# A change to a kernel

A Trainium2 kernel in raw Bass. Each change is traced through the code before it is run; then its result is given, and at the end why.

## The inputs

From the reference program:

~~~python
D_MODEL = 1024
BATCH = 1
SEQ = 256
DEPTH = 1
EPS = 1e-5
HYENA_WIDTH = D_MODEL // 2
SHORT_CONV = 3
FILTER_EMB_DIM = 17
FILTER_BANDS = (FILTER_EMB_DIM - 1) // 2
FILTER_HIDDEN = 64
DECAY_TARGET = 1e-2
FAST_DECAY_PCT = 0.3
SLOW_DECAY_PCT = 1.5
ATTN_HEADS = 4
ATTN_HEAD_DIM = 64
ATTN_V_DIM = 2 * ATTN_HEAD_DIM
ATTN_WIDTH = ATTN_HEADS * ATTN_V_DIM
Q_BLOCK = 128
N_BRANCHES = 2
IN_COLS = 3 * HYENA_WIDTH + 3 * ATTN_WIDTH + N_BRANCHES * D_MODEL
N_EXPERTS = 32
TOP_K = 4
D_EXPERT = D_MODEL
SWIGLU_LIMIT = 7.0
SWIGLU_ALPHA = 1.702
EXPERT_BLOCK = 256
kernel_name = "hybrid_hyena_diffattn_moe_adaln"
~~~

The reference program's inputs, by name, type and shape:

~~~text
x: float32 [1, 256, 1024]
c: float32 [1, 1024]
w_ada: float32 [1, 1024, 6144]
b_ada: float32 [1, 6144]
norm_mix_g: float32 [1, 1024]
w_in: float32 [1, 1024, 5120]
b_in: float32 [1, 5120]
hy_conv_w: float32 [1, 3, 1536]
hy_conv_b: float32 [1, 1536]
filt_w1: float32 [1, 17, 64]
filt_b1: float32 [1, 64]
filt_w2: float32 [1, 64, 64]
filt_b2: float32 [1, 64]
filt_w3: float32 [1, 64, 64]
filt_b3: float32 [1, 64]
filt_w4: float32 [1, 64, 1024]
filt_freq: float32 [1, 64]
hy_d_skip: float32 [1, 512]
lambda_qk: float32 [1, 4, 64]
attn_subln_g: float32 [1, 128]
w_hy_out: float32 [1, 512, 1024]
w_attn_out: float32 [1, 512, 1024]
w_mix_out: float32 [1, 1024, 1024]
norm_ffn_g: float32 [1, 1024]
w_router: float32 [1, 1024, 32]
b_router: float32 [1, 32]
w_gate_up: float32 [1, 32, 1024, 2048]
b_gate_up: float32 [1, 32, 2048]
w_down: float32 [1, 32, 1024, 1024]
b_down: float32 [1, 32, 1024]
final_norm_g: float32 [1024]
~~~

## The kernel

This version passes the check below. Parts that the changes do not touch are left out, as marked.

~~~python
import math
from contextlib import ExitStack
import concourse.bass as bass
from concourse import mybir
F32 = mybir.dt.float32
I32 = mybir.dt.int32
U32 = mybir.dt.uint32
ALU = mybir.AluOpType
ACT = mybir.ActivationFunctionType
AX = mybir.AxisListType
P = 128
D = 1024
L = 256
TT = L // P
KD = D // P
HW = 512
CT = HW // P
HEADS = 4
E = 32
# ... lines 20 to 22 left out
ITEMS = 48
EXTRA = ITEMS - E
EPS = 1e-5
LAM_INIT = 0.2
SLOPES = [2.0 ** (-8.0 * (h + 1) / HEADS) for h in range(HEADS)]
# ... lines 28 to 38 stand in the diff
    f = np.arange(L)
    ang = 2.0 * np.pi * np.outer(t, f) / (2 * L)
    dft = np.concatenate([np.cos(ang), np.sin(ang)], axis=1)
    dft[:, L] = np.cos(np.pi * t)
    wt = np.full(2 * L, 2.0)
    wt[0] = wt[L] = 1.0
    inv = (dft * wt[None, :] / (2 * L)).T
    tl = np.linspace(0.0, 1.0, L, dtype=np.float32)[:, None]
    w = (np.float32(2.0 * math.pi) * np.arange(L, dtype=np.float32)[:, None] / np.float32(L)).astype(np.float32)
    fr = np.linspace(1e-4, 7, 8, dtype=np.float32)[None, :]
# ... lines 49 to 56 stand in the diff
    put("ident", np.eye(P))
    put("tri", (r[:, None] < r[None, :]).astype(np.float32))
    put("iota", r[None, :])
    put("ones", 1.0)
    put("lane", r[:, None])
    put("lane32", r[:, None] % E)
    put("odd", 1 + 2 * np.arange(8)[None, :])
    put("quad", (r[:, None] % E == np.arange(E)[None, :]).astype(np.float32))
    put("item", np.arange(ITEMS)[None, :])
# ... lines 66 to 73 stand in the diff
        top = [0]
        def region(name, words):
            regions[name] = (top[0], words)
            top[0] += words
        for name, words in (
                ("ring", 24576), ("dft", 1024), ("inv", 1024), ("qm", 2048), ("ur", 12 * 258), ("uc", 3072),
                ("kf", 2560), ("x", 2048), ("adr", 1536), ("on", 512), ("xn", 2048), ("ht", 2048),
                ("kt", 1024), ("ve", 1024), ("sc", 1024), ("at", 512), ("ab", 512),
                ("g1b", 1024), ("g2b", 1024), ("gub", 1024),
                ("tab", TABW), ("prm", 128), ("prmT", 128), ("lam", 256), ("bv", 512), ("br", 32),
                ("cs", 256), ("mask", 128), ("actT2", 512), ("modc", 48), ("tiny", 1040)):
# ... lines 85 to 87 left out
        ps = ctx.enter_context(nc.psum_tensor("ps", [P, 8, 512], F32))
        def at(name, off=0, words=None):
            o, w = regions[name]
            words = w - off if words is None else words
            assert off + words <= w, name
            return arena[:, o + off:o + off + words]
        def tab(name):
            o, w = TAB[name]
            return at("tab", o, w)
# ... lines 97 to 99 left out
        ident, tri, iota, ones, lane = tab("ident"), tab("tri"), tab("iota"), tab("ones"), tab("lane32")
        dist = tab("dist").rearrange("p (q k) -> p q k", q=TT)
        ring = [at("ring", 4096 * s, 4096) for s in range(6)]
# ... lines 103 to 106 left out
        xn = at("xn").rearrange("p (t d) -> p t d", t=TT)
        gate_hy = at("xn").rearrange("p (c t) -> p c t", c=KD)
        hT = at("ht").rearrange("p (k t) -> p k t", k=KD)
# ... lines 110 to 112 left out
        merged = at("ht").rearrange("p (c t) -> p c t", c=KD)
        ucv = at("uc").rearrange("p (c t) -> p c t", c=12)
        x0T, x1T, vT = ucv[:, 0:4], ucv[:, 4:8], ucv[:, 8:12]
        y_hyT, y_atT = x0T, x1T
        gate_at = [ucv[:, 8 + i, :] if i < 4 else at("ur", 2048 + 256 * (i - 4), 256) for i in range(KD)]
        w4 = at("ur", 0, 1024)
# ... lines 119 to 125 stand in the diff
        dft = at("dft").rearrange("p (t f) -> p t f", t=TT)
        inv = at("inv").rearrange("p (f t) -> p f t", f=4)
        qT = at("qm", 0, 1024).rearrange("p (h t) -> p h t", h=HEADS)
        kT = at("kt").rearrange("p (h t) -> p h t", h=HEADS)
        ve = at("ve").rearrange("p (t e) -> p t e", t=TT)
        sc = [at("sc", 512 * j, 512).rearrange("p (c k) -> p c k", c=2) for j in range(2)]
        flat = [at("sc", 512 * j, 512) for j in range(2)]
        ab = [at("ab", 256 * j, 256) for j in range(2)]
        aT = [at("at", 256 * j, 256).rearrange("p (k q) -> p k q", k=TT) for j in range(2)]
# ... lines 135 to 141 stand in the diff
        modc = at("modc").rearrange("p (g q j) -> p g q j", g=3, q=4)
        gate1B, gate2B = at("g1b"), at("g2b")
        gs2 = lambda k: modc[:, 2, k // 4, k % 4:k % 4 + 1]
        sh2 = lambda k: modc[:, 1, 2 + k // 4, k % 4:k % 4 + 1]
        x1 = at("xn").rearrange("p (t d) -> p t d", t=TT)
# ... lines 147 to 152 left out
        ss, rs, ss4 = tiny(2), tiny(2), tiny(4)
        lamcol, lam2, negm, sums, rinv, rlam = tiny(1), tiny(2), tiny(4), tiny(4), tiny(4), tiny(2)
# ... lines 155 to 161 left out
        which = tiny(8).rearrange("p (k t) -> p k t", k=TOPK)
# ... lines 163 to 170 left out
        ef = tiny(ITEMS)
        ohI = tiny(ITEMS + 2)
# ... lines 173 to 180 left out
        mixed_gate, squares = tab("dist"), at("kf", 2024, 512)
        GT = oh_words
        hTp = at("ht", 0, 1024).rearrange("p (k s) -> p k s", k=KD)
# ... lines 184 to 187 left out
        actT = tab("dist").rearrange("p (j s) -> p j s", j=4)
# ... lines 189 to 191 left out
        mask = at("mask").rearrange("p (i s) -> p i s", i=2)
        fin = at("xn").rearrange("p (t d) -> p t d", t=TT)
        zT = at("sc", 0, 256)
# ... lines 195 to 208 stand in the diff
            u_ps u_sb v_sb vT_rdy vt_ps vt_sb V_ps Y_rdy yT_ps yhy_rdy lam_a lam_e
            s_ps s_sb negm_rdy exp_done a_rdy aT_ps aT_sb o_ps o_sq on_rdy oT_ps oT_sb
            rb_ps rb_sb pj_ps pj_sb gat_rdy mix_ps x1_rdy out0_done x1_sq  x1T_ps bc_sb x1T_dve x1T_act exc_sb
            log_ps top_rdy top_exp m_rdy rank_ps cnt_ps cnt_sb ex_ps g_all gt_ps gt_sb tables sel0_rdy m01_rdy ga0_act ga0_dve
# ... lines 213 to 215 left out
        S = {n: sem(n) for n in names}
        s_front = [sem(f"front_in{j}") for j in range(6)]
# ... lines 218 to 230 left out
        def sig(eng, ins, name, value):
            ins.then_inc(S[name], 1)
            eng.wait_ge(S[name], value)
        w_ada, w_in = a["w_ada"], a["w_in"]
        ada_after = {1: (1, 0), 3: (1, 1), 4: (2, 0), 5: (2, 1)}
        blocks = [("ada", 0, j) for j in range(4)]
        for j in range(6):
            blocks.append(("in", j, 0))
            if j in ada_after:
                g, pair = ada_after[j]
# ... lines 241 to 252 stand in the diff
                return a["w_attn_out"][0].rearrange("(k p) n -> p k n", p=P)
            rows = a["w_mix_out"][0, 512 * i:512 * (i + 1), :]
            return rows.rearrange("(k p) (h n) -> h p k n", p=P, h=2) if i else rows.rearrange("(k p) n -> p k n", p=P)
        def block_view(b):
            kind = b[0]
            if b == ("mix", 1, 0):
                return ring[where[b] % 6].rearrange("p (h k n) -> p h k n", h=2, k=4)
            k = {"ada": 2, "in": 8, "hy": 4, "att": 4, "mix": 4}[kind]
# ... lines 261 to 266 stand in the diff
        NS = len(slots)
        A0, DA, B0, DB, PAIR = 0, NJ, NJ + NC, 2 * NJ + NC, 2 * (NJ + NC)
# ... lines 269 to 271 left out
        uses_before = [sum(n % NS == k for n in range(PAIR * FIXED)) for k in range(NS)]
# ... lines 273 to 282 left out
        fgB = slots[fixed_slot[1]][:, 0:D]
# ... lines 284 to 286 left out
        def _(sp):
            def wait_used(b):
                kind, i, j = b
                if kind == "ada":
                    sp.wait_ge(S["ada_used"], 4 * i + j + 1)
                elif kind == "in":
                    sp.wait_ge(S["u_ps"], 2 * i + 2)
                elif kind == "mix":
# ... lines 295 to 323 stand in the diff
                    .rearrange("o p n -> p (o n)")
                sp.dma_start(dst, src).then_inc(landed, 16)
            def down(place_, expert, c):
                dst, landed, _ = place_
                src = w_dn[expert, c] if isinstance(expert, int) else w_dn[bass.ds(expert, 1), c]\
                    .rearrange("o p n -> p (o n)")
                sp.dma_start(dst, src).then_inc(landed, 16)
# ... lines 331 to 343 left out
            sp.wait_ge(S["pj_sb"], KD)
# ... lines 345 to 348 left out
            dst, landed, _ = place(0, B0 + 3)
            sp.wait_ge(S["mix_ps"], 3)
            sp.dma_start(dst[:, 0:2048], w_gu[1, 3][:, 0:2048]).then_inc(landed, 16)
            wait_used(blocks[-1])
            sp.dma_start(dst[:, 2048:4096], w_gu[1, 3][:, 2048:4096]).then_inc(landed, 16)
# ... lines 354 to 389 left out
            first_again, landed, _ = place(0, DB + 1)
# ... lines 391 to 396 left out
            sp.wait_ge(S["tables"], 2)
            n_pairs = sp.value_load(table_i[0:1, 48:49], min_val=E // 2, max_val=ITEMS // 2)
            with sp.Fori(FIXED, n_pairs) as p:
                looped_pair(p, expert_of(p * 2), expert_of(p * 2 + 1))
            q = sp.value_load(table_i[0:1, 49:50], min_val=E // 2 - 1, max_val=ITEMS // 2 - 1)
            sp.wait_ge(S["consumed"], used(q, NJ))
            sp.dma_start(fgB, a["final_norm_g"][:].partition_broadcast(P)).then_inc(S["fg_in"], 16)
            for n, h in enumerate((1, 0)):
                sp.wait_ge(S["fin_rdy"], n + 1)
                sp.dma_start(out[0, P:2 * P, 512 * h:512 * (h + 1)], fin[:, 1, 512 * h:512 * (h + 1)])\
                    .then_inc(S["out_done"], 16)
            sp.wait_ge(S["out0_done"], 16 * 2)
# ... lines 409 to 415 stand in the diff
            nc.gpsimd.memset(uraw[:, :, 257:258], 0.0).then_inc(S["pad_zero"], 1)
        @block.tensor
        def _(pe):
            mm = pe.matmul
# ... lines 420 to 446 stand in the diff
                for q in range(4):
                    last = mm(ps[32 * q:32 * q + 32, b, :], ones[:, 0:32], w[:, 0, q * 512:(q + 1) * 512],
                              start=(pair == 0), stop=(pair == 1))
                last.then_inc(S["ada_used"], 2)
            def ada_cols(g, b):
# ... lines 452 to 494 stand in the diff
                if n >= 3:
                    m = n - 3
                    if m in (10, 11):
                        pe.wait_ge(S["v_sb"], m - 9)
                    else:
                        pe.wait_ge(S["u_sb"], m + 1 if m < 10 else m - 1)
                b = n % 3
                if blk == 5:
                    for k in range(KD):
                        last = mm(bank(b), hT[:, k, half * P:(half + 1) * P], w[:, k, :],
                                  start=(k == 0), stop=(k == KD - 1))
# ... lines 506 to 519 stand in the diff
                    ada_pair(g, 5 + g, pair)
            pe.wait_ge(S["vT_rdy"], 1)
            for t in range(TT):
                for c in range(CT):
                    last = pe.transpose(bank(3 + t, 128, c * 128), vT[:, c, t * P:(t + 1) * P], ident)
                last.then_inc(S["vt_ps"], 1)
            unit(12)
            pe.wait_ge(S["vt_sb"], 2)
            unit(13)
            pe.wait_ge(S["ada1_sb"], 1)
            pe.wait_ge(S["ada2_sb"], 1)
            for f in range(4):
                for t in range(TT):
                    last = mm(bank(4 + f), dft[:, t, f * P:(f + 1) * P], vtc[:, t, :],
# ... lines 534 to 550 left out
            pe.wait_ge(S["inv_in"], 16)
# ... lines 552 to 570 left out
            def attention_gate(i):
                m = i // 2
                if i % 2 == 0:
                    if m == 1:
                        pe.wait_ge(S["mc_sb"], 3)
# ... lines 576 to 586 left out
            def router_bias():
                pe.wait_ge(S["mc_sb"], 3)
                pe.wait_ge(S["wr_in"], 16)
# ... lines 590 to 596 left out
            ada_cols(1, 1).then_inc(S["mc_ps"], 1)
            pe.wait_ge(S["ada2_sb"], 2)
            ada_cols(2, 2).then_inc(S["mc_ps"], 1)
# ... lines 600 to 638 left out
            mix = [front_in(("mix", i, 0)) for i in range(2)]
# ... lines 640 to 671 left out
            residual_turned(0, range(KD)).then_inc(S["x1T_ps"], 1)
# ... lines 673 to 685 left out
            residual_turned(1, range(4, KD)).then_inc(S["x1T_ps"], 1)
            router(0, range(4, KD)).then_inc(S["log_ps"], 1)
# ... lines 688 to 690 left out
            router(1, range(4, KD)).then_inc(S["log_ps"], 1)
# ... lines 692 to 721 left out
            def expert_sums():
                pe.wait_ge(S["cnt_sb"], 2)
                mm(bank(1, 48, 384), cntT2[0:E, :], tri[0:E, 0:48], start=True, stop=True).then_inc(S["ex_ps"], 1)
# ... lines 725 to 879 left out
            pe.wait_ge(S["tables"], 2)
            n_pairs = pe.value_load(table_i[0:1, 48:49], min_val=E // 2, max_val=ITEMS // 2)
# ... lines 882 to 888 left out
                scattered(t, h, True).then_inc(S["sc_part"], 1)
        @block.scalar
# ... lines 891 to 926 stand in the diff
            act.dma_start(at("br"), a["b_router"][0].partition_broadcast(P)).then_inc(S["br_in"], 16)
            act.dma_start(inv, a["t_inv"].rearrange("(f p) t -> p f t", p=P)).then_inc(S["inv_in"], 16)
# ... lines 929 to 944 stand in the diff
                    src = ps[:, n % 3, c * 256:(c + 1) * 256]
                    i = 2 * n + c
                    if n < 6:
                        last = A(uraw[:, i, 1:257], src, ACT.Identity, bias=col(C_BHY + i))
                    elif n < 8:
                        h = i - 12
                        last = A(qT[:, h, :], src, ACT.Identity, bias=col(C_BQ + h))
                    elif n < 10:
                        last = A(kT[:, i - 16, :], src, ACT.Identity, bias=col(C_BK + i - 16))
                    else:
                        last = A(gate_hy[:, i - 24, :], src, ACT.Sigmoid, bias=col(C_BG + i - 24))
                last.then_inc(S["u_sb"], 1)
            act.wait_ge(S["pad_zero"], 2)
            for n in range(10):
                evacuate(n)
            for t in range(TT):
                act.wait_ge(S["vt_ps"], t + 1)
                A(vtc[:, t, :], ps[:, 3 + t, :], ACT.Copy).then_inc(S["vt_sb"], 1)
# ... lines 963 to 971 left out
            for j in range(2 * HEADS):
                act.wait_ge(S["negm_rdy"], j + 1)
                for c in range(2):
                    last = A(sc[j % 2][:, c, :], sc[j % 2][:, c, :], ACT.Exp, scale=0.125,
                             bias=negm[:, 2 * (j % 2) + c:2 * (j % 2) + c + 1],
# ... lines 977 to 981 left out
                if j % 2:
# ... lines 983 to 986 left out
                    for c in range(2):
                        last = A(gate_at[2 * m + c], ps[:, m % 3, c * 256:(c + 1) * 256], ACT.Identity,
                                 bias=col(C_BG + 8 + 2 * m + c))
                    last.then_inc(S["u_sb"], 1)
                if j in (4, 7):
# ... lines 992 to 995 left out
                    A(at("bv"), ps[:, 6 + t, :], ACT.Square).then_inc(S["o_sq"], 1)
            for n, g in enumerate((at("uc", 2048, 1024), at("ur", 2048, 1024))):
                act.wait_ge(S["u_sb"], 16 + 2 * n)
                A(g, g, ACT.Sigmoid).then_inc(S["gat_rdy"], 1)
# ... lines 1000 to 1010 left out
            def columns_in(t, half):
                act.wait_ge(S["x1T_ps"], 1 + t + half * t)
                A(hT[:, 4 * half:4 * half + 4, t * P:(t + 1) * P],
                  ps[:, 5, :].rearrange("p (k t) -> p k t", k=4), ACT.Copy).then_inc(S["x1T_act"], 1)
# ... lines 1015 to 1027 left out
            A(gexp, gexp, ACT.Exp).then_inc(S["top_exp"], 1)
            def sigmoid(i):
                act.wait_ge(S["g_rdy"], i + 1)
                A(s_sb, g_sb, ACT.Sigmoid, scale=1.702).then_inc(S["sig_rdy"], 1)
            def act_copy(i, dst=actT):
                act.wait_ge(S["tr_done"], i + 1)
                A(dst.rearrange("p j s -> p (j s)"), ps[:, 7, :], ACT.Copy).then_inc(S["actT_rdy"], 1)
            def gathered_half(p, half):
                act.wait_ge(S["ga_done"], p * 2 + (half + 3))
                for kk in range(4):
                    k = 4 * half + kk
                    last = A(hTp[:, k, :], ps[:, 7 - half, kk * P:(kk + 1) * P], ACT.Identity,
                             scale=gs2(k), bias=sh2(k))
# ... lines 1041 to 1044 left out
            def pair_of(p):
# ... lines 1046 to 1048 left out
                if isinstance(p, int) and p == 0:
                    act.wait_ge(S["gt_ps"], 1)
                    A(GT[64:64 + E, :], ps[0:E, 6, 0:256], ACT.Copy).then_inc(S["gt_sb"], 1)
# ... lines 1052 to 1062 left out
            act.wait_ge(S["tables"], 2)
# ... lines 1064 to 1079 left out
        def _(v):
# ... lines 1081 to 1093 left out
            def rstd_start(dst, src, n):
                w = dst.shape[1]
                m = nwt[:, 0:w]
                step(V.tensor_scalar(m, src, 1.0 / n, EPS, ALU.mult, ALU.add))
                step(V.tensor_scalar(dst.bitcast(I32), m.bitcast(I32), -0.5, float(0x5F3759DF), ALU.mult, ALU.add))
            def rstd_round(dst, done=None):
                w = dst.shape[1]
                m, t = nwt[:, 0:w], nwt[:, 4:4 + w]
                step(V.scalar_tensor_tensor(t, dst, -0.5, dst, ALU.mult, ALU.mult))
                step(V.tensor_tensor(t, t, m, ALU.mult))
                last = V.scalar_tensor_tensor(dst, t, 1.5, dst, ALU.add, ALU.mult)
# ... lines 1105 to 1107 left out
                    last.then_inc(done, 1)
            def rstd(dst, src, n, done=None):
                rstd_start(dst, src, n)
# ... lines 1111 to 1118 stand in the diff
                step(V.tensor_scalar(turns[0:64, :], ang[0:64, :], 1.0 / TWO_PI, magic, ALU.mult, ALU.add))
                step(V.tensor_scalar(turns[0:64, :], turns[0:64, :], -magic, None, ALU.add))
                for part in (6.28125, 0.0019350051879882812, 3.019915981956753e-07):
# ... lines 1122 to 1130 stand in the diff
            cb = at("on", 0, 8)
            step(V.tensor_tensor(cb, at("cs", 0, 8), prmT[:, C_C:C_C + 8], ALU.mult))
            sig(v, V.tensor_copy(cs, cb.unsqueeze(2).to_broadcast([P, KD, 32])), "silu_c", 1)
# ... lines 1134 to 1193 stand in the diff
                        if j % 2 == 0 and kk == 0:
                            total = w[:, 0, :]
                            ins = V.tensor_scalar(total, total, c, None, ALU.mult)
                        else:
                            ins = V.scalar_tensor_tensor(total, w[:, kk, :], c, total, ALU.mult, ALU.add)
                        if j % 2 and kk:
# ... lines 1200 to 1202 left out
            for i in range(12):
# ... lines 1204 to 1206 left out
                wcol = lambda j: col(C_W + 12 * j + i)
# ... lines 1208 to 1215 left out
            v.wait_ge(S["bv_in"], 16)
# ... lines 1217 to 1269 left out
            def head_turned(t):
                v.wait_ge(S["oT_ps"], t + 1)
                V.tensor_scalar(y_atT[:, :, t * P:(t + 1) * P], ps[:, 3, :].rearrange("p (h q) -> p h q", h=HEADS),
                                col(C_SG), 1.0 - LAM_INIT, ALU.mult, ALU.mult).then_inc(S["oT_sb"], 1)
# ... lines 1274 to 1284 left out
            for j in range(1, 2 * HEADS):
# ... lines 1286 to 1291 left out
                if j == 1:
                    gs_cols = at("modc", 32, KD).unsqueeze(2).to_broadcast([P, KD, E])
                    v.wait_ge(S["rb_ps"], 1)
                    v.wait_ge(S["br_in"], 16)
# ... lines 1296 to 1318 left out
            def rows_of(p):
                src = ohI[:, bass.ds(p * 2, 2)] if not isinstance(p, int) else ohI[:, 2 * p:2 * p + 2]
                V.tensor_copy(mask, src.unsqueeze(2).to_broadcast([P, 2, SLOTS])).then_inc(S["mask_rdy"], 1)
# ... lines 1322 to 1379 left out
            def blocks_beyond(dst, cnt, tmp, signal=None):
                step(V.tensor_scalar(dst, cnt, 64.0, None, ALU.is_gt))
                for n, edge in enumerate((128.0, 192.0)):
                    step(V.tensor_scalar(tmp, cnt, edge, None, ALU.is_gt))
                    ins = V.tensor_tensor(dst, dst, tmp, ALU.add)
# ... lines 1385 to 1391 left out
                step(V.tensor_tensor(tmpe, exc[:, 0:E], tab("item")[:, 0:E], ALU.subtract))
# ... lines 1393 to 1396 left out
                step(V.tensor_tensor(wrk, wrk, wide(tab("item")[:, 0:E]), ALU.add))
# ... lines 1398 to 1408 left out
            def select(st):
                for k in range(TOPK):
                    for t in range(TT):
# ... lines 1412 to 1414 left out
                        else:
                            ins = V.scalar_tensor_tensor(Sel[:, t, :], iota, s, Sel[:, t, :], ALU.is_equal, ALU.add)
# ... lines 1417 to 1423 left out
            def weigh(st):
                for k in range(TOPK):
                    for t in range(TT):
                        dst = Wt if k == 0 else Wtmp
# ... lines 1428 to 1471 left out
                step(V.tensor_scalar(tmpe[:, 0:8], tab("odd"), exc[:, 40:41], None, ALU.is_le))
                step(V.tensor_reduce(pairs_f[:, 0:1], tmpe[:, 0:8], AX.X, ALU.add))
                step(V.tensor_scalar(pairs_f[:, 0:1], pairs_f[:, 0:1], float(E // 2), None, ALU.add))
                sig(v, V.tensor_copy(table_i[0:1, 0:ITEMS], ef[0:1, :]), "tables", 1)
                for n in range(1, 3):
                    step(V.tensor_scalar(pairs_f[:, n:n + 1], pairs_f[:, 0:1], -float(n), None, ALU.add))
                sig(v, V.tensor_copy(table_i[0:1, 48:51], pairs_f[0:1, 0:3]), "tables", 2)
# ... lines 1479 to 1526 left out
            v.wait_ge(S["tables"], 2)
# ... lines 1528 to 1542 left out
            step(V.tensor_tensor(ss, halves[:, :, 0], halves[:, :, 1], ALU.add))
            rstd(rs, ss, D, S["fin_rs"])
            v.wait_ge(S["fin_rs"], 1)
            V.scalar_tensor_tensor(fin[:, 1, 512:1024], ps[:, 3, :], rs[:, 1:2], fgB[:, 512:1024], ALU.mult, ALU.mult)\
                .then_inc(S["fin_rdy"], 1)
            V.tensor_scalar(fin[:, 1, 0:512], fin[:, 1, 0:512], rs[:, 1:2], None, ALU.mult).then_inc(S["fin_rdy"], 1)
def kernel(**inputs):
    import numpy as np
    import concourse.bacc as bacc
# ... lines 1552 to 1563 stand in the diff
    out = nc.dram_tensor("out_0", (1, L, D), F32, kind="ExternalOutput").ap()
    build(nc, aps, out)
    r = run_bass_kernel_spmd(nc, [arrays], core_ids=[0])
    return r.results[0]["out_0"]
~~~

## The check

Each version is built for the chip and then run in the instruction-level simulator with its race detector on. The run must end, and the outputs must be finite and agree with the reference within bounds. A version can fail by a data race, a semaphore race, a deadlock, NaN or inf, wrong values, a read of memory that it has not written, or a refusal by the build. The simulator fills memory that was never written with NaN and refuses most reads of bytes that still belong to an earlier tile.

## Change 1, to the kernel above

~~~diff
--- before.py
+++ after.py
@@ -28,11 +28,17 @@
 TWO_PI = 2.0 * math.pi
 TAB = {}
 _at = 0
-for _name, _w in (("ident", P), ("tri", P), ("iota", P), ("ones", P), ("lane", 1), ("lane32", 1), ("odd", 8), ("quad", E),
-                  ("item", ITEMS), ("dist", TT * L)):
+for _name, _w in (("ident", P), ("ones", P), ("lane", 1), ("lane32", 1), ("odd", 8), ("quad", E), ("item", ITEMS),
+                  ("tri", P), ("iota", P), ("dist", TT * L)):
     TAB[_name] = (_at, _w)
     _at += _w
 TABW = _at
+TAB1 = TAB["tri"][0]
+C_C, C_BHY, C_BQ, C_BK, C_BG, C_W, C_CB, C_DS, C_SG, C_F, C_BA, C_GM, C_ROW = \
+    0, 8, 20, 24, 28, 44, 80, 92, 96, 97, 101, 117, 125
+PACKED = ("c", "hy_conv_w", "hy_conv_b", "hy_d_skip", "attn_subln_g", "norm_mix_g", "filt_b1", "filt_b2", "filt_b3",
+          "filt_freq", "t_z", "filt_w1", "filt_w2", "filt_w3")
+FILT = (("z", L), ("w1", 64), ("w2", 64), ("w3", 64))
 def host_tables():
     import numpy as np
     t = np.arange(L)
@@ -49,8 +55,6 @@
     z = np.concatenate([tl, np.cos(fr * w), -np.sin(fr * w)], axis=1)
     deltas = np.linspace(math.log(1e-2) / 1.5, math.log(1e-2) / 0.3, HW, dtype=np.float32)
     decay = np.exp(-tl * np.abs(deltas))
-    back = decay.copy()
-    back[0] = 0.0
     tab = np.zeros((P, TABW), np.float32)
     put = lambda n, v: tab.__setitem__((slice(None), slice(TAB[n][0], TAB[n][0] + TAB[n][1])), v)
     r = np.arange(P)
@@ -66,8 +70,36 @@
     dist = np.abs(np.arange(L)[:, None] - np.arange(L)[None, :]).reshape(TT, P, L)
     put("dist", dist.transpose(1, 0, 2).reshape(P, TT * L))
     c = lambda a: np.ascontiguousarray(a, np.float32)
-    return {"t_small": tab, "t_dft": c(dft), "t_inv": c(inv), "t_z": c(z.T),
-            "t_decay": c(np.stack([decay, back]))}
+    by_rows = lambda a: a.reshape(TT, P, HW).transpose(1, 0, 2).reshape(P, TT * HW)
+    return {"t_small": c(tab[:, :TAB1]), "t_late": c(tab[:, TAB1:]), "t_dft": c(by_rows(dft)), "t_inv": c(inv), "t_z": c(z.T),
+            "t_decay": c(by_rows(decay))}
+def columns(v):
+    import numpy as np
+    cols = np.zeros((P, P), np.float32)
+    def put(c, rows):
+        rows = rows.reshape(-1, P)
+        cols[:, c:c + len(rows)] = rows.T
+    put(C_C, v["c"])
+    put(C_BHY, v["b_in"][0, 0:2560])
+    put(C_BG, v["b_in"][0, 3072:5120])
+    put(C_W, v["hy_conv_w"])
+    put(C_CB, v["hy_conv_b"])
+    put(C_DS, v["hy_d_skip"])
+    put(C_SG, v["attn_subln_g"])
+    put(C_BA, v["b_ada"][0, 0:2048])
+    put(C_GM, v["norm_mix_g"])
+    for i, name in enumerate(("filt_b1", "filt_b2", "filt_b3", "filt_freq")):
+        cols[0:64, C_F + i] = v[name][0]
+    cols[1:, C_ROW] = 1.0
+    return cols
+def filter_pack(v):
+    import numpy as np
+    pack = np.zeros((64, sum(w for _, w in FILT)), np.float32)
+    pack[0:17, 0:L] = v["t_z"]
+    pack[0:17, L:L + 64] = v["filt_w1"][0]
+    pack[:, L + 64:L + 128] = v["filt_w2"][0]
+    pack[:, L + 128:L + 192] = v["filt_w3"][0]
+    return pack
 def build(nc, a, out):
     with ExitStack() as ctx:
         regions = {}
@@ -119,7 +151,7 @@
         kplus = at("ur", 1024, 1024).rearrange("p (t c) -> p t c", t=TT)
         kback = at("on")
         kminus = at("uc", 2048, 1024).rearrange("p (t c) -> p t c", t=TT)
-        decay = at("uc", 0, 2048).rearrange("p (s t c) -> p s t c", s=2, t=TT)
+        decay = at("uc", 0, 1024).rearrange("p (t c) -> p t c", t=TT)
         kA = at("kf", 0, 1024).rearrange("p (f c) -> p f c", f=2)
         kN = at("kf", 1024, 512)
         kB = at("kf", 1536, 1024).rearrange("p (f c) -> p f c", f=2)
@@ -135,7 +167,7 @@
         on = at("on")
         adr = [at("adr", 512 * g, 512) for g in range(3)]
         gain = at("at")
-        prm, prmT = at("prm"), at("prmT")
+        prmT = at("prmT")
         cs = at("cs").rearrange("p (k r) -> p k r", k=KD)
         wr = at("lam").rearrange("p (k e) -> p k e", k=KD)
         wr_scaled = at("cs").rearrange("p (k e) -> p k e", k=KD)
@@ -195,14 +227,13 @@
         w1, w2, w3 = at("sc", 256, 64), at("sc", 320, 64), at("sc", 384, 64)
         hid = at("qm", 0, 256)
         ang, turns = at("kt", 0, 256), at("kt", 256, 256)
-        C_C, C_BHY, C_BQ, C_BK, C_BG, C_W, C_CB, C_DS, C_SG, C_F = 0, 8, 20, 24, 28, 44, 80, 92, 96, 97
         def col(c, p0=0, p1=P):
             return prmT[p0:p1, c:c + 1]
         def sem(name):
             return ctx.enter_context(nc.semaphore(name))
-        names = """tab_in x_in prm_in filt_in decay_in dft_in inv_in ada_in lam_in bv_in br_in wr_in gain_in
+        names = """tab_in late_in x_in prm_in filt_in w4_in decay_in dft_in inv_in ada_in lam_in bv_in br_in wr_in gain_in
             gub_in bd_in fg_in out_done bd_sb
-            prm_zero  pad_zero prmT_ps prmT_sb sig_c silu_c
+            pad_zero sig_c silu_c
             f1_ps f2_ps f3_ps f4_ps ang_1 ang_2 ang_3 hid_1 hid_2 hid_3 filt_sb
             weighted x_sq xn_rdy xT_ps ada_used ada0_sb ada1_sb ada2_sb mc_ps
             mc_sb h1_sb h1_act kA_ps kN_ps kB_ps kA_sb kf_done
@@ -241,12 +272,16 @@
                 blocks += [("ada", g, 2 * pair), ("ada", g, 2 * pair + 1)]
         blocks += [("in", j, 0) for j in range(6, 10)] + [("hy", 0, 0), ("att", 0, 0), ("mix", 0, 0), ("mix", 1, 0)]
         where = {b: n for n, b in enumerate(blocks)}
+        HALVES = (("ada", 0, 3), ("mix", 1, 0))
+        def front_count(b):
+            n = where[b]
+            return 16 * (n // 6 + 1 + sum(where[h] % 6 == n % 6 and where[h] <= n for h in HALVES))
         def block_source(b):
             kind, i, j = b
             if kind == "ada":
-                return w_ada[0, 256 * j:256 * (j + 1), 2048 * i:2048 * (i + 1)].rearrange("(k p) n -> p k n", p=P)
+                return w_ada[i, j]
             if kind == "in":
-                return w_in[0, :, 512 * i:512 * (i + 1)].rearrange("(k p) n -> p k n", p=P)
+                return w_in[i]
             if kind == "hy":
                 return a["w_hy_out"][0].rearrange("(k p) n -> p k n", p=P)
             if kind == "att":
@@ -261,6 +296,7 @@
             return ring[where[b] % 6].rearrange("p (k n) -> p k n", k=k)
         w_gu, w_dn = a["w_gate_up"], a["w_down"]
         in8, in9, hy, att, mix0, mix1 = (ring[where[b] % 6] for b in blocks[-6:])
+        front_words = lambda b: ring[where[b] % 6] if b[0] in ("ada", "in") else block_view(b)
         slots = [in8, span("dft", 0, 4096), in9, span("kt", 0, 4096), hy, att, span("ur", 4096, 4096), span("ur", 0, 4096),
                  mix0, mix1, span("x", 0, 4096)]
         HALVED = 9
@@ -295,29 +331,24 @@
                     sp.wait_ge(S["mix_ps"], 1 if i == 0 else 5)
                 else:
                     sp.wait_ge(S["pj_ps"], KD)
-            sp.dma_start(at("tab"), a["t_small"]).then_inc(S["tab_in"], 16)
-            sp.wait_ge(S["prm_zero"], 1)
-            rows = lambda v: v.rearrange("(r n) -> r n", n=P)
-            pieces = [(C_C, 8, rows(a["c"][0])), (C_BHY, 20, rows(a["b_in"][0, 0:2560])),
-                      (C_BG, 16, rows(a["b_in"][0, 3072:5120])),
-                      (C_W, 36, a["hy_conv_w"][0].rearrange("j (r n) -> (j r) n", n=P)), (C_CB, 12, rows(a["hy_conv_b"][0])),
-                      (C_DS, 4, rows(a["hy_d_skip"][0])), (C_SG, 1, a["attn_subln_g"])]
-            for r0, n, src in pieces:
-                sp.dma_start(prm[r0:r0 + n, :], src).then_inc(S["prm_in"], 16)
-            for r, name in ((C_F, "filt_b1"), (C_F + 1, "filt_b2"), (C_F + 2, "filt_b3"), (C_F + 3, "filt_freq")):
-                sp.dma_start(prm[r:r + 1, 0:64], a[name]).then_inc(S["prm_in"], 16)
+            sp.dma_start(prmT, a["t_cols"]).then_inc(S["prm_in"], 16)
+            tables = {0: (at("tab", 0, TAB1), a["t_small"], "tab_in"), 1: (at("uc", 0, 1024), a["t_decay"], "decay_in"),
+                      3: (at("dft"), a["t_dft"], "dft_in"), 4: (at("tab", TAB1, TABW - TAB1), a["t_late"], "late_in")}
             for n, b in enumerate(blocks):
                 if n >= 6:
                     wait_used(blocks[n - 6])
                 if b == ("mix", 1, 0):
                     for h in range(2):
                         sp.dma_start(block_view(b)[:, h, :, :], block_source(b)[h]).then_inc(s_front[n % 6], 16)
+                elif b == ("ada", 0, 3):
+                    for h in range(2):
+                        sp.dma_start(front_words(b)[:, 2048 * h:2048 * (h + 1)], block_source(b)[:, 2048 * h:2048 * (h + 1)])\
+                            .then_inc(s_front[n % 6], 16)
                 else:
-                    sp.dma_start(block_view(b), block_source(b)).then_inc(s_front[n % 6], 16)
-                if n == 0:
-                    sp.dma_start(decay, a["t_decay"].rearrange("s (t p) c -> p s t c", p=P)).then_inc(S["decay_in"], 16)
-                elif n == 2:
-                    sp.dma_start(dft, a["t_dft"].rearrange("(t p) f -> p t f", p=P)).then_inc(S["dft_in"], 16)
+                    sp.dma_start(front_words(b), block_source(b)).then_inc(s_front[n % 6], 16)
+                if n in tables:
+                    dst, src, name = tables[n]
+                    sp.dma_start(dst, src).then_inc(S[name], 16)
             def gate_up(place_, expert, j):
                 dst, landed, _ = place_
                 src = w_gu[expert, j] if isinstance(expert, int) else w_gu[bass.ds(expert, 1), j]\
@@ -409,7 +440,6 @@
             sp.wait_ge(S["out_done"], 16 * 2)
         @block.gpsimd
         def _(pool):
-            nc.gpsimd.memset(prm, 0.0).then_inc(S["prm_zero"], 1)
             pool.wait_ge(S["filt_sb"], TT)
             pool.wait_ge(S["kB_ps"], 2)
             nc.gpsimd.memset(uraw[:, :, 0:1], 0.0).then_inc(S["pad_zero"], 1)
@@ -420,27 +450,23 @@
             def bank(b, n=512, o=0):
                 return ps[:, b, o:o + n]
             def front_in(b):
-                n = where[b]
-                pe.wait_ge(s_front[n % 6], 16 * (n // 6 + 1) + 16 * (b == ("mix", 1, 0)))
+                pe.wait_ge(s_front[where[b] % 6], front_count(b))
                 return block_view(b)
-            pe.wait_ge(S["tab_in"], 16)
-            pe.wait_ge(S["prm_in"], 16 * 11)
-            pe.transpose(bank(3, 128), prm, ident).then_inc(S["prmT_ps"], 1)
-            pe.wait_ge(S["filt_in"], 16 * 5)
+            pe.wait_ge(S["filt_in"], 16)
             mm(ps[0:64, 0, 0:256], w1[0:17, :], zT[0:17, :], start=True, stop=True).then_inc(S["f1_ps"], 1)
             pe.wait_ge(S["hid_1"], 1)
             mm(ps[0:64, 1, 0:256], w2[0:64, :], hid[0:64, :], start=True, stop=True).then_inc(S["f2_ps"], 1)
-            pe.wait_ge(S["hid_2"], 1)
-            mm(ps[0:64, 2, 0:256], w3[0:64, :], hid[0:64, :], start=True, stop=True).then_inc(S["f3_ps"], 1)
-            def ada_first(b, js):
-                for j in js:
-                    w = front_in(("ada", 0, j))
-                    for kk in range(2):
-                        k = 2 * j + kk
-                        for q in range(4):
-                            last = mm(ps[32 * q:32 * q + 32, b, :], cs[:, k, :], w[:, kk, q * 512:(q + 1) * 512],
-                                      start=(k == 0), stop=(k == KD - 1))
-                    last.then_inc(S["ada_used"], 1)
+            def ada_first(b, j):
+                w = block_view(("ada", 0, j))
+                n = where[("ada", 0, j)]
+                for kk in range(2):
+                    if kk == 0 or ("ada", 0, j) in HALVES:
+                        pe.wait_ge(s_front[n % 6], 16 * (kk + 1))
+                    k = 2 * j + kk
+                    for q in range(4):
+                        last = mm(ps[32 * q:32 * q + 32, b, :], cs[:, k, :], w[:, kk, q * 512:(q + 1) * 512],
+                                  start=(k == 0), stop=(k == KD - 1))
+                last.then_inc(S["ada_used"], 1)
             def ada_pair(g, b, pair):
                 pe.wait_ge(S["weighted"], 2 * (g - 1) + pair + 1)
                 w = block_view(("ada", g, 2 * pair))
@@ -452,43 +478,42 @@
                 for j in range(4):
                     last = pe.transpose(bank(b, 128, j * 128), adr[g][:, j * P:(j + 1) * P], ident)
                 return last
+            turned_in = (1, 2, 4, 5)
             def rows_turned(ks):
                 for k in ks:
                     for t in range(TT):
-                        last = pe.transpose(bank(k // 2, 128, (k % 2) * 256 + t * 128), xn[:, t, k * P:(k + 1) * P],
+                        last = pe.transpose(bank(turned_in[k // 2], 128, (k % 2) * 256 + t * 128), xn[:, t, k * P:(k + 1) * P],
                                             ident)
                 return last
             pe.wait_ge(S["silu_c"], 1)
-            pe.wait_ge(S["prmT_sb"], 1)
-            ada_first(3, (0,))
+            ada_first(3, 0)
+            pe.wait_ge(S["hid_2"], 1)
+            mm(ps[0:64, 2, 0:256], w3[0:64, :], hid[0:64, :], start=True, stop=True).then_inc(S["f3_ps"], 1)
+            ada_first(3, 1)
             pe.wait_ge(S["hid_3"], 1)
-            for s in range(2):
-                for t in range(TT):
+            pe.wait_ge(S["w4_in"], 16)
+            for t in range(TT):
+                for s in range(2):
                     mm(bank(4 + 2 * s + t), hid[0:64, t * P:(t + 1) * P], w4[0:64, s * HW:(s + 1) * HW],
                        start=True, stop=True).then_inc(S["f4_ps"], 1)
-            ada_first(3, (1,))
+            pe.wait_ge(S["tab_in"], 16)
             pe.wait_ge(S["xn_rdy"], 1)
-            rows_turned(range(6))
-            ada_first(3, (2,))
-            pe.wait_ge(S["dft_in"], 16)
-            pe.wait_ge(S["filt_sb"], TT)
+            rows_turned(range(4))
+            ada_first(3, 2)
+            pe.wait_ge(S["filt_sb"], 1)
+            rows_turned((4, 5))
+            pe.wait_ge(S["filt_sb"], 2)
+            rows_turned((6, 7)).then_inc(S["xT_ps"], 1)
+            ada_first(3, 3)
             def spectrum(b, f0, taps):
                 for t in range(TT):
                     last = mm(bank(b), dft[:, t, f0:f0 + P], taps[:, t, :], start=(t == 0), stop=(t == TT - 1))
                 return last
+            pe.wait_ge(S["dft_in"], 16)
             spectrum(6, 0, kplus)
+            pe.wait_ge(S["ada0_sb"], 1)
+            ada_cols(0, 3).then_inc(S["mc_ps"], 1)
             spectrum(7, 128, kplus).then_inc(S["kA_ps"], 1)
-            ada_first(3, (3,))
-            spectrum(4, 256, kplus).then_inc(S["kN_ps"], 1)
-            pe.wait_ge(S["ada0_sb"], 2)
-            ada_cols(0, 5).then_inc(S["mc_ps"], 1)
-            rows_turned((6, 7)).then_inc(S["xT_ps"], 1)
-            pe.wait_ge(S["mc_sb"], 1)
-            spectrum(5, 256, kminus).then_inc(S["kB_ps"], 1)
-            pe.wait_ge(S["kA_sb"], 1)
-            spectrum(6, 384, kminus).then_inc(S["kB_ps"], 1)
-            pe.wait_ge(S["h1_sb"], 1)
-            pe.wait_ge(S["h1_act"], 1)
             def unit(n):
                 blk, half = n // 2, n % 2
                 w = front_in(("in", blk, 0))
@@ -506,14 +531,25 @@
                 else:
                     for c in range(2):
                         cc = 2 * half + c
-                        for k in range(KD):
+                        for kk in range(KD):
+                            k = kk // 2 + 4 * (kk % 2) if n == 0 else kk
+                            if n == 0 and c == 0:
+                                pe.wait_ge(S["h1_act" if kk % 2 else "h1_sb"], kk // 2 + 1)
                             last = mm(bank(b, 256, c * 256), w[:, k, cc * P:(cc + 1) * P], hT[:, k, :],
-                                      start=(k == 0), stop=(k == KD - 1))
+                                      start=(kk == 0), stop=(kk == KD - 1))
                 last.then_inc(S["u_ps"], 1)
-            for blk in range(6):
+            unit(0)
+            pe.wait_ge(S["mc_sb"], 1)
+            spectrum(3, 256, kplus).then_inc(S["kN_ps"], 1)
+            pe.wait_ge(S["kA_sb"], 1)
+            spectrum(6, 256, kminus).then_inc(S["kB_ps"], 1)
+            spectrum(7, 384, kminus).then_inc(S["kB_ps"], 1)
+            unit(1)
+            pe.wait_ge(S["late_in"], 16)
+            for blk in range(1, 6):
                 unit(2 * blk)
                 unit(2 * blk + 1)
-                if blk == 0:
+                if blk == 1:
                     pe.wait_ge(S["kf_done"], 1)
                 if blk in ada_after:
                     g, pair = ada_after[blk]
@@ -891,36 +927,42 @@
         def _(act):
             A = nc.scalar.activation
             step = Steps(act, S["act_step"])
-            for dst, name in ((zT[0:17, :], a["t_z"]), (w1[0:17, :], a["filt_w1"][0]), (w2[0:64, :], a["filt_w2"][0]),
-                              (w3[0:64, :], a["filt_w3"][0]), (w4[0:64, :], a["filt_w4"][0])):
-                act.dma_start(dst, name).then_inc(S["filt_in"], 16)
+            act.dma_start(at("sc", 0, 448)[0:64, :], a["t_filt"]).then_inc(S["filt_in"], 16)
             act.dma_start(x, a["x"][0].rearrange("(t p) d -> p t d", p=P)).then_inc(S["x_in"], 16)
-            for q in range(4):
-                act.dma_start(adr[0][32 * q:32 * q + 32, :], a["b_ada"][0, 512 * q:512 * (q + 1)].partition_broadcast(32))\
-                    .then_inc(S["gain_in"], 16)
-            for r0, name in ((0, "norm_ffn_g"), (64, "norm_mix_g")):
-                for h in range(2):
-                    act.dma_start(gain[r0 + 32 * h:r0 + 32 * h + 32, :],
-                                  a[name][0, 512 * h:512 * (h + 1)].partition_broadcast(32)).then_inc(S["gain_in"], 16)
-            act.dma_start(at("lam"), a["lambda_qk"][0].rearrange("a b -> (a b)").partition_broadcast(P))\
-                .then_inc(S["lam_in"], 16)
+            act.dma_start(w4[0:64, :], a["filt_w4"][0]).then_inc(S["w4_in"], 16)
             def bias_rows(g):
                 for q in range(4):
                     o = g * 2048 + q * 512
                     act.dma_start(adr[g][32 * q:32 * q + 32, :], a["b_ada"][0, o:o + 512].partition_broadcast(32))\
                         .then_inc(S["ada_in"], 16)
-            act.wait_ge(S["prmT_sb"], 1)
+            act.wait_ge(S["prm_in"], 16)
             sig(act, A(at("cs", 0, 8), prmT[:, C_C:C_C + 8], ACT.Sigmoid), "sig_c", 1)
             def sine(n):
                 act.wait_ge(S[f"ang_{n}"], 1)
                 A(hid[0:64, :], ang[0:64, :], ACT.Sin).then_inc(S[f"hid_{n}"], 1)
-            for n in range(1, 4):
-                sine(n)
+            sine(1)
             act.wait_ge(S["x_in"], 16)
             for t in range(TT):
                 A(xn[:, t, :], x[:, t, :], ACT.Square, accum_out=ss[:, t:t + 1]).then_inc(S["x_sq"], 1)
+            sine(2)
+            sine(3)
+            act.wait_ge(S["mc_sb"], 1)
+            act.wait_ge(S["xT_ps"], 1)
+            for k in range(KD // 2, KD):
+                A(hT[:, k, :], ps[:, k // 2 + 2, (k % 2) * 256:(k % 2) * 256 + 256], ACT.Identity,
+                  scale=modc[:, 0, 2 + k // 4, k % 4:k % 4 + 1], bias=modc[:, 0, k // 4, k % 4:k % 4 + 1])\
+                    .then_inc(S["h1_act"], 1)
+            act.wait_ge(S["kA_ps"], 1)
+            step(A(kA[:, 0, :], ps[:, 6, :], ACT.Copy))
+            step(A(kN, ps[:, 6, :], ACT.Copy))
+            sig(act, A(kA[:, 1, :], ps[:, 7, :], ACT.Copy), "kA_sb", 1)
+            act.dma_start(at("lam"), a["lambda_qk"][0].rearrange("a b -> (a b)").partition_broadcast(P))\
+                .then_inc(S["lam_in"], 16)
             bias_rows(1)
             bias_rows(2)
+            for h in range(2):
+                act.dma_start(gain[32 * h:32 * h + 32, :],
+                              a["norm_ffn_g"][0, 512 * h:512 * (h + 1)].partition_broadcast(32)).then_inc(S["gain_in"], 16)
             act.dma_start(at("bv"), a["b_in"][0, 2560:3072].partition_broadcast(P)).then_inc(S["bv_in"], 16)
             for b in range(2):
                 act.dma_start(sel_bias[E * b:E * b + E, :], a["b_gate_up"][0, :, D * b:D * (b + 1)]).then_inc(S["gub_in"], 16)
@@ -929,16 +971,6 @@
             act.wait_ge(S["lam_a"], 1)
             sig(act, A(lam2, lam2, ACT.Exp), "lam_e", 1)
             act.dma_start(wr, a["w_router"][0].rearrange("(k p) e -> p k e", p=P)).then_inc(S["wr_in"], 16)
-            act.wait_ge(S["kA_ps"], 1)
-            step(A(kA[:, 0, :], ps[:, 6, :], ACT.Copy))
-            step(A(kN, ps[:, 6, :], ACT.Copy))
-            sig(act, A(kA[:, 1, :], ps[:, 7, :], ACT.Copy), "kA_sb", 1)
-            act.wait_ge(S["mc_sb"], 1)
-            act.wait_ge(S["xT_ps"], 1)
-            for k in range(KD // 2, KD):
-                last = A(hT[:, k, :], ps[:, k // 2, (k % 2) * 256:(k % 2) * 256 + 256], ACT.Identity,
-                         scale=modc[:, 0, 2 + k // 4, k % 4:k % 4 + 1], bias=modc[:, 0, k // 4, k % 4:k % 4 + 1])
-            last.then_inc(S["h1_act"], 1)
             def evacuate(n):
                 act.wait_ge(S["u_ps"], n + 1)
                 for c in range(2):
@@ -1111,8 +1143,6 @@
                 rstd_round(dst)
                 rstd_round(dst)
                 rstd_round(dst, done)
-            v.wait_ge(S["prmT_ps"], 1)
-            sig(v, V.tensor_copy(prmT, ps[:, 3, 0:128]), "prmT_sb", 1)
             def angle(n, src):
                 step(V.tensor_scalar(ang[0:64, :], src, col(C_F + n - 1, 0, 64), col(C_F + 3, 0, 64), ALU.add, ALU.mult))
                 magic = 1.5 * 2.0 ** 23
@@ -1122,9 +1152,7 @@
                     step(V.scalar_tensor_tensor(ang[0:64, :], turns[0:64, :], -part, ang[0:64, :], ALU.mult, ALU.add))
                 pi = 3.1415925
                 V.tensor_scalar(ang[0:64, :], ang[0:64, :], pi, -pi, ALU.min, ALU.max).then_inc(S[f"ang_{n}"], 1)
-            v.wait_ge(S["tab_in"], 16)
-            step(V.tensor_copy(ef[:, 0:E], tab("item")[:, 0:E]))
-            step(V.tensor_scalar(ohI[:, 0:E], ef[:, 0:E], lane, None, ALU.is_equal))
+            v.wait_ge(S["prm_in"], 16)
             v.wait_ge(S["f1_ps"], 1)
             angle(1, ps[0:64, 0, 0:256])
             v.wait_ge(S["sig_c"], 1)
@@ -1134,60 +1162,69 @@
             v.wait_ge(S["hid_1"], 1)
             v.wait_ge(S["f2_ps"], 1)
             angle(2, ps[0:64, 1, 0:256])
+            v.wait_ge(S["x_sq"], TT)
+            rstd(rs, ss, D)
             v.wait_ge(S["hid_2"], 1)
             v.wait_ge(S["f3_ps"], 1)
             angle(3, ps[0:64, 2, 0:256])
-            v.wait_ge(S["lam_in"], 16)
-            lam = at("lam").rearrange("p (a b d) -> p a b d", a=2, b=2)
-            lprod = at("on", 8, 128).rearrange("p (a d) -> p a d", a=2)
-            step(V.tensor_tensor(lprod, lam[:, :, 0, :], lam[:, :, 1, :], ALU.mult))
-            sig(v, V.tensor_reduce(lam2, lprod, AX.X, ALU.add), "lam_a", 1)
-            v.wait_ge(S["x_sq"], TT)
-            rstd(rs, ss, D)
             step(V.tensor_scalar(xn[:, 0, :], x[:, 0, :], rs[:, 0:1], None, ALU.mult))
             V.tensor_scalar(xn[:, 1, :], x[:, 1, :], rs[:, 1:2], None, ALU.mult).then_inc(S["xn_rdy"], 1)
-            v.wait_ge(S["f4_ps"], 4)
             v.wait_ge(S["decay_in"], 16)
             for t in range(TT):
-                step(V.tensor_tensor(kminus[:, t, :], ps[:, 4 + t, :], decay[:, 0, t, :], ALU.mult))
-                step(V.tensor_tensor(kback, ps[:, 6 + t, :], decay[:, 1, t, :], ALU.mult))
+                v.wait_ge(S["f4_ps"], 2 * t + 2)
+                step(V.tensor_tensor(kminus[:, t, :], ps[:, 4 + t, :], decay[:, t, :], ALU.mult))
+                if t == 0:
+                    step(V.scalar_tensor_tensor(kback, ps[:, 6 + t, :], col(C_ROW), decay[:, t, :], ALU.mult, ALU.mult))
+                else:
+                    step(V.tensor_tensor(kback, ps[:, 6 + t, :], decay[:, t, :], ALU.mult))
                 step(V.tensor_tensor(kplus[:, t, :], kminus[:, t, :], kback, ALU.add))
                 sig(v, V.tensor_tensor(kminus[:, t, :], kminus[:, t, :], kback, ALU.subtract), "filt_sb", t + 1)
             def ada_rows(g, b, gains):
                 v.wait_ge(S["ada_used"], 4 * g + 4)
-                v.wait_ge(S["gain_in" if g == 0 else "ada_in"], 16 * 8)
+                v.wait_ge(S["ada_in"], 16 * 8)
                 sig(v, V.tensor_tensor(adr[g], ps[:, b, :], adr[g], ALU.add), f"ada{g}_sb", 1)
                 if gains is not None:
                     r = slice(gains, gains + 64)
-                    v.wait_ge(S["gain_in"], 16 * 8)
+                    v.wait_ge(S["gain_in"], 16 * 2)
                     sig(v, V.scalar_tensor_tensor(adr[g][r, :], adr[g][r, :], 1.0, gain[r, :], ALU.add, ALU.mult),
                         f"ada{g}_sb", 2)
             def ada_columns(g, b):
                 v.wait_ge(S["mc_ps"], g + 1)
                 src = ps[:, b, :].rearrange("p (j q r) -> p q j r", j=4, q=4)[:, :, :, 0]
                 sig(v, V.tensor_copy(modc[:, g, :, :], src), "mc_sb", g + 1)
-            def modulated(shift, scale):
-                for k in range(KD // 2):
-                    last = V.tensor_scalar(hT[:, k, :], ps[:, k // 2, (k % 2) * 256:(k % 2) * 256 + 256],
-                                           scale(k), shift(k), ALU.mult, ALU.add)
-                return last
-            ada_rows(0, 3, 64)
-            ada_columns(0, 5)
+            v.wait_ge(S["ada_used"], 4)
+            V.tensor_copy(adr[0], ps[:, 3, :]).then_inc(S["ada0_sb"], 1)
+            v.wait_ge(S["mc_ps"], 1)
+            mod0 = ps[:, 3, :].rearrange("p (j q r) -> p q j r", j=4, q=4)[:, :, :, 0]
+            step(V.tensor_tensor(modc[:, 0, :, :], mod0, prmT[:, C_BA:C_BA + 16].rearrange("p (q j) -> p q j", q=4), ALU.add))
+            sig(v, V.scalar_tensor_tensor(modc[:, 0, 2:4, :], modc[:, 0, 2:4, :], 1.0,
+                                          prmT[:, C_GM:C_GM + 8].rearrange("p (q j) -> p q j", q=2), ALU.add, ALU.mult),
+                "mc_sb", 1)
             v.wait_ge(S["xT_ps"], 1)
-            mc = lambda g, i: modc[:, g, i // 4, i % 4:i % 4 + 1]
-            modulated(lambda k: mc(0, k), lambda k: mc(0, 8 + k)).then_inc(S["h1_sb"], 1)
+            for k in range(KD // 2):
+                V.tensor_scalar(hT[:, k, :], ps[:, 1 + k // 2, (k % 2) * 256:(k % 2) * 256 + 256], modc[:, 0, 2, k:k + 1],
+                                modc[:, 0, 0, k:k + 1], ALU.mult, ALU.add).then_inc(S["h1_sb"], 1)
+            v.wait_ge(S["tab_in"], 16)
+            step(V.tensor_copy(ef[:, 0:E], tab("item")[:, 0:E]))
+            step(V.tensor_scalar(ohI[:, 0:E], ef[:, 0:E], lane, None, ALU.is_equal))
+            v.wait_ge(S["lam_in"], 16)
+            lam = at("lam").rearrange("p (a b d) -> p a b d", a=2, b=2)
+            lprod = at("on", 8, 128).rearrange("p (a d) -> p a d", a=2)
+            step(V.tensor_tensor(lprod, lam[:, :, 0, :], lam[:, :, 1, :], ALU.mult))
+            sig(v, V.tensor_reduce(lam2, lprod, AX.X, ALU.add), "lam_a", 1)
+            v.wait_ge(S["late_in"], 16)
             v.wait_ge(S["kA_sb"], 1)
             v.wait_ge(S["kN_ps"], 1)
-            step(V.tensor_copy(kN[0:1, :], ps[0:1, 4, :]))
+            step(V.tensor_copy(kN[0:1, :], ps[0:1, 3, :]))
             v.wait_ge(S["kB_ps"], 1)
-            step(V.tensor_copy(kB[:, 0, :], ps[:, 5, :]))
+            step(V.tensor_copy(kB[:, 0, :], ps[:, 6, :]))
             step(V.memset(kB[0:1, 0, :], 0.0))
             v.wait_ge(S["kB_ps"], 2)
-            sig(v, V.tensor_copy(kB[:, 1, :], ps[:, 6, :]), "kf_done", 1)
+            sig(v, V.tensor_copy(kB[:, 1, :], ps[:, 7, :]), "kf_done", 1)
             def weigh_pair(g, pair):
                 for j in (2 * pair, 2 * pair + 1):
                     n = where[("ada", g, j)]
-                    v.wait_ge(s_front[n % 6], 16 * (n // 6 + 1))
+                    v.wait_ge(s_front[n % 6], front_count(("ada", g, j)))
                     w = block_view(("ada", g, j))
                     for kk in range(2):
                         c = cs[:, 2 * j + kk, 0:1]
@@ -1552,12 +1589,19 @@
     from concourse.bass_utils import run_bass_kernel_spmd
     nc = bacc.Bacc("TRN2", target_bir_lowering=False, num_devices=1, dynamic_dma_scratch_size=1024)
     arrays, aps = {}, {}
-    for name, value in list(inputs.items()) + list(host_tables().items()):
-        v = np.asarray(value)
+    given = {name: np.asarray(value) for name, value in list(inputs.items()) + list(host_tables().items())}
+    given["t_cols"], given["t_filt"] = columns(given), filter_pack(given)
+    for name in PACKED:
+        del given[name]
+    for name, v in given.items():
         if name == "w_gate_up":
             v = v[0].reshape(E, 4, 2, P, 2 * FE).transpose(0, 1, 3, 2, 4).reshape(E, 4, P, 4 * FE)
         elif name == "w_down":
             v = v[0].reshape(E, 2, 4, P, D).transpose(0, 1, 3, 2, 4).reshape(E, 2, P, 4 * D)
+        elif name == "w_ada":
+            v = v[0].reshape(4, 2, P, 3, 2048).transpose(3, 0, 2, 1, 4).reshape(3, 4, P, 4096)
+        elif name == "w_in":
+            v = v[0].reshape(KD, P, 10, 512).transpose(2, 1, 0, 3).reshape(10, P, 4096)
         v = np.ascontiguousarray(v)
         arrays["in_" + name] = v
         aps[name] = nc.dram_tensor("in_" + name, v.shape, mybir.dt.from_np(v.dtype), kind="ExternalInput").ap()
~~~

### Trace

1. The diff, in order.
- Tables: `TAB` is reordered and split at `TAB1`; new column map `C_BA, C_GM, C_ROW`; `columns`, `filter_pack`.
- Buffers: `decay` shrinks to `uc` 0..1024; `prm` goes; semaphores `late_in`, `w4_in` come; `prm_zero`, `prmT_ps`, `prmT_sb` go.
- Ring: `HALVES`, `front_count`, `front_words`; block ("ada", 0, 3) is loaded by two DMAs on `s_front[3]`; `tables` are issued at n = 0, 1, 3, 4.
- Pool: the memset of `prm` goes.
- PE: the `prm` transpose goes; `ada_first` takes one j; `turned_in = (1, 2, 4, 5)`; spectra go to banks 6, 7, 3, 6, 7; `unit(0)` interleaves k; `late_in` is waited.
- ACT: DMAs and sines are reordered; `h1_act` counts per k; the kA copies move.
- VectorE: `modc` group 0 is built from columns; `h1_sb` counts per k; `back` comes from `C_ROW`; waits move.
- Host: `w_ada`, `w_in` are repacked; `PACKED` inputs are deleted.

2. Are the column indices right? C_F 97 plus 4 gives 101; C_BA plus 16 gives 117; C_GM plus 8 gives 125; `C_ROW` is 125, within 128. `b_in[0, 0:2560]` is 20 rows, C_BHY 8..27. `cols[1:, C_ROW] = 1.0` leaves partition 0 at zero, and `col(C_ROW)` is used only for t = 0. That reproduces `back[0] = 0.0`.

3. Do the packed shapes fit? `t_filt` is 256 + 192 = 448 words; `zT` is at `sc` 0, w1 at 256, w2 at 320, w3 at 384, which match the pack. `by_rows` works on 256 × 512 for both dft and decay, giving 1024 words. `w_ada` [1024, 6144] reshapes to (4, 2, P, 3, 2048), then (3, 4, P, 4096), k before n, as `block_view` reads it. `w_in` likewise gives (10, P, 4096). These match.

4. Who writes `tab` before it is read? PE waits `tab_in` before `rows_turned`, the first use of `ident` in the printed lines. VectorE waits `tab_in` before `tab("item")`. `tri`, `iota` and `dist` wait on `late_in` in PE and VectorE. `prmT` is waited through `prm_in` by ACT and VectorE. No printed reader is left without a writer.

5. PSUM banks, early part. Bank 0 holds f1, read by `angle(1)`; `unit(0)` comes long after `hid_1`. Banks 1 and 2 hold f2 and f3; `hid_3` precedes `rows_turned(range(4))`, which fills banks 1 and 2. f4 uses 4 + 2s + t: 4, 6 for t = 0 and 5, 7 for t = 1, and VectorE waits `f4_ps` 2, then 4. Rows (4, 5) go to bank 4 after `filt_sb` 1, rows (6, 7) to bank 5 after `filt_sb` 2. The VectorE reads of 4 and 5 are complete by those signals. The readers agree: VectorE reads `1 + k // 2` (1, 1, 2, 2), ACT reads `k // 2 + 2` (4, 4, 5, 5).

6. Bank 3. `ada_first(3, j)` accumulates k = 0..7; VectorE waits `ada_used` 4, copies to `adr[0]` and raises `ada0_sb`; PE then runs `ada_cols(0, 3)`. `mc_sb` 1 follows the read of `mod0`, and `spectrum(3, 256, kplus)` waits for it. Banks 6 and 7 are rewritten after `kA_sb`, the last of three ACT copies. `ada_pair(1, 6, 0)` at blk 1 is behind `kf_done`. These close.

7. `unit(0)`: for c = 0, kk = 0 waits `h1_sb` 1 for k = 0, kk = 1 waits `h1_act` 1 for k = 4, and kk = 7 waits `h1_act` 4 for k = 7. The order 0, 4, 1, 5, ... covers all eight, and start/stop follow kk. `unit(1)` writes bank 1, by then read, since `h1_sb` reached 4. The modulation values check too: `modc[:, 0, 2:4]` receives (1 + scale) × `C_GM` columns, and the shift is q = 0, 1.

8. Deadlock? PE f1, VectorE angle 1, ACT sine 1, f2; ACT `x_sq` needs only x; VectorE angle 2 precedes its `x_sq` wait; sine 2, f3 after `ada_first(3, 0)`, whose `silu_c` VectorE gives after `sig_c`. ACT's lambda DMA is issued after `kA_sb`, and VectorE's `lam_in` wait sits ahead of its own `kA_sb` wait, while `kA_ps` needs only `filt_sb`, `dft_in` and `ada0_sb`, all earlier. ACT's `mc_sb` and `xT_ps` waits are met by then. No cycle appears.

9. The split block. `where[("ada", 0, 3)]` is 3, so SP issues, with no wait between them, `front_words(b)[:, 2048 * h:...]` for h = 0 and 1, both `.then_inc(s_front[n % 6], 16)` on `s_front[3]`. PE in `ada_first(3, 3)`: `pe.wait_ge(s_front[n % 6], 16 * (kk + 1))`, so 16 at kk = 0, then a matmul on `w[:, 0, ...]`, then 32 at kk = 1.
Does 16 mean that half 0 has landed? Half 0 and half 1 are both in flight. Each is 128 partitions, so 16 engines each add 1. The Trainium skill's DMA page says two in-flight DMAs sharing a semaphore can fill a count with early completions of the later one, and that completion is not FIFO per issuing engine. Eight engines done with both halves give 16 while eight others still owe half 0. Words 0..2047 can then be stale in some partitions.

10. Is there anything else that orders the halves? SP does no wait between the two issues, and one shared queue is no substitute by the same page. PE has waited `filt_sb` and others, none of which concerns this load. The other split block, ("mix", 1, 0), is read through `front_in` with `front_count`, n = 25: 16 × (4 + 1 + 1) = 96, which counts both halves at once, so it has no such partial wait. The printed `ada_in` wait is likewise for all 8 of its DMAs. The partial wait at kk = 0 is new with this change.

11. Later users of `s_front[3]`: n = 9 needs 16 × (2 + 1) = 48, and `front_count` gives it. `wait_used` puts that load after `ada_used` 4, so the total is consistent. Only the intermediate value is ambiguous.

12. Weighing. Banks, columns, shapes and order of engines close. The partial wait on 16 with two unordered 16-increments outstanding is a wait that either increment can help meet. It stands on every schedule as a missing order, though the data may happen to be right in a given run. A checker that takes same-queue DMAs as ordered would let it through, which is the remaining chance. The forecast is a semaphore race on `s_front[3]`.

Verdict before the run: it fails with a semaphore race (chance of passing: 29 in 100).

### Result

The version failed with a semaphore race.

~~~text
SemaphoreRace: PE (I-714) waits for semaphore $234 front_in3 >= 16, which can be met by SP (I-58) (incremented it to 16) and also by SP (I-59) (incremented it to 32): on hardware the wait may pass after either.
~~~

## Trying a fix

Step 9 found this fault: PE's `front_in3 >= 16` is the `kk == 0` wait on `s_front[3]`; I-58 and I-59 are the two SP half-loads, raising it to 16 and 32. The second half needs its own semaphore, which keeps the early start on half 0.

~~~diff
--- before.py
+++ after.py
@@ -232,5 +232,5 @@
         def sem(name):
             return ctx.enter_context(nc.semaphore(name))
-        names = """tab_in late_in x_in prm_in filt_in w4_in decay_in dft_in inv_in ada_in lam_in bv_in br_in wr_in gain_in
+        names = """tab_in late_in x_in prm_in filt_in w4_in ada03_in decay_in dft_in inv_in ada_in lam_in bv_in br_in wr_in gain_in
             gub_in bd_in fg_in out_done bd_sb
             pad_zero sig_c silu_c
@@ -273,5 +273,5 @@
         blocks += [("in", j, 0) for j in range(6, 10)] + [("hy", 0, 0), ("att", 0, 0), ("mix", 0, 0), ("mix", 1, 0)]
         where = {b: n for n, b in enumerate(blocks)}
-        HALVES = (("ada", 0, 3), ("mix", 1, 0))
+        HALVES = (("mix", 1, 0),)
         def front_count(b):
             n = where[b]
@@ -344,5 +344,5 @@
                     for h in range(2):
                         sp.dma_start(front_words(b)[:, 2048 * h:2048 * (h + 1)], block_source(b)[:, 2048 * h:2048 * (h + 1)])\
-                            .then_inc(s_front[n % 6], 16)
+                            .then_inc(S["ada03_in"] if h else s_front[n % 6], 16)
                 else:
                     sp.dma_start(front_words(b), block_source(b)).then_inc(s_front[n % 6], 16)
@@ -461,6 +461,8 @@
                 n = where[("ada", 0, j)]
                 for kk in range(2):
-                    if kk == 0 or ("ada", 0, j) in HALVES:
-                        pe.wait_ge(s_front[n % 6], 16 * (kk + 1))
+                    if kk == 0:
+                        pe.wait_ge(s_front[n % 6], 16)
+                    elif j == 3:
+                        pe.wait_ge(S["ada03_in"], 16)
                     k = 2 * j + kk
                     for q in range(4):
~~~

Each half now has one semaphore with one outstanding increment, so neither wait can be met by the other DMA. `s_front[3]` gets 16 per load; without the block in `HALVES`, `front_count` gives 32 at n = 9, after `ada_used` 4, which follows both waits. The change removed three semaphores and added two, so one more restores the old total. The main risk is a second fault hidden behind the race in the reordered front part; its printed bank and buffer orders close. Chance of passing: 83 in 100.

The patched version passed the check.

The run confirms that separate counts remove the race and that no second fault shows in the check; it was not run on a chip. The patch cures the fault: 16 on `s_front[3]` now counts only half 0 of this block, and 16 on `ada03_in` only half 1. Both halves are still issued back to back and PE may still start on half 0, so nothing of the change is given up.

## Why change 1 failed

The rule comes from the message and from the Trainium skill's DMA page: two DMAs in flight on one semaphore can fill a count before the earlier one has fully landed, so only the total of both is a safe wait. Before the change, one DMA loaded the whole block and PE waited for its full 16 before either half. On a chip, PE could multiply by words that half 0 had not yet written; this is the first load of its ring slot.

The trace in hindsight. Step 9 decided it, with the right pair and the right count. Steps 10 and 11 recount correctly: the last mix block is n = 25, count 96, and the n = 9 load counts 48 in the failing version; in the patched version it counts 32.

Step 8 has two false claims. "`kA_ps` needs only `filt_sb`, `dft_in` and `ada0_sb`": PE also passes `tab_in`, `xn_rdy`, `hid_3`, `w4_in` and the `s_front` waits before it. "ACT `x_sq` needs only x": ACT also passes `prm_in` and `ang_1` through `sine(1)` first. Neither makes a cycle.

Step 12's doubt, whether the checker takes same-queue DMAs as ordered, is settled: it did not let the wait through.

To carry over. When a wait counts only some of a semaphore's increments, as when one load is split into several DMAs so that the consumer can start on the first part, check that every increment that the wait does not count is ordered after the wait or after the increments that it counts. DMAs in flight together have no such order: give each its own semaphore, or make the issuer wait for the first one's full count before it issues the next.
